# A change to a kernel

A Trainium2 kernel in raw Bass. Each change is traced through the code before it is run; then its result is given, and at the end why.

## The inputs

From the reference program:

~~~python
D_MODEL = 1024
BATCH = 1
SEQ = 512
DEPTH = 2
DEC_BATCH = 8
DEC_SEQ = 8
PAST_LEN = 1024
PAGE_SIZE = 128
N_A = DEPTH // 2
N_B = DEPTH - N_A
DN_HEADS = 6
DN_DK = 128
DN_DV = 128
DN_CONV = 4
DN_CHUNK = 64
DN_QKV = DN_HEADS * (2 * DN_DK + DN_DV)
DN_WIDTH = DN_HEADS * DN_DV
SB_HEADS = 12
SB_DH = 64
SB_WIDTH = SB_HEADS * SB_DH
SB_BIAS_INIT = -9.0
Q_BLOCK = 128
N_MEM = 256
MEM_HEADS = 4
MEM_DH = 64
MEM_WIDTH = MEM_HEADS * MEM_DH
D_FF = 2816
FFN_CONV = 3
EPS = 1e-6
A_DN_COLS = DN_QKV + DN_WIDTH + 2 * DN_HEADS
A_IN_COLS = A_DN_COLS + MEM_WIDTH
A_MIX = DN_WIDTH + MEM_WIDTH
B_IN_COLS = SB_WIDTH + MEM_WIDTH
B_MIX = SB_WIDTH + MEM_WIDTH
kernel_name = "yoco_deltanet_stickbreaking_decoder_step"
~~~

The reference program's inputs, by name, type and shape:

~~~text
x_prompt: float32 [1, 512, 1024]
x_sample: float32 [8, 8, 1024]
mem_prompt: float32 [1, 256, 1024]
cache_k: float32 [80, 128, 12, 64]
cache_v: float32 [80, 128, 12, 64]
page_table: int32 [8, 8]
cache_mem_k: float32 [2, 8, 256, 4, 64]
cache_mem_v: float32 [2, 8, 256, 4, 64]
state_dn: float32 [1, 8, 6, 128, 128]
state_dn_conv: float32 [1, 8, 3, 2304]
state_ffn_conv: float32 [2, 8, 2, 5632]
norm_mix_pre: float32 [2, 1024]
norm_mix_post: float32 [2, 1024]
norm_ffn_pre: float32 [2, 1024]
norm_ffn_post: float32 [2, 1024]
w_in_a: float32 [1, 1024, 3340]
w_out_a: float32 [1, 1024, 1024]
dn_conv_w: float32 [1, 4, 2304]
dn_a_log: float32 [1, 6]
dn_dt_bias: float32 [1, 6]
dn_o_gain: float32 [1, 128]
kv_norm: float32 [1024]
w_kv: float32 [1024, 1536]
w_in_b: float32 [1, 1024, 1024]
w_out_b: float32 [1, 1024, 1024]
sb_bias: float32 [1, 12]
mem_norm: float32 [2, 1024]
w_mem_kv: float32 [2, 1024, 512]
ffn_w_up: float32 [2, 1024, 5632]
ffn_conv_w: float32 [2, 3, 5632]
ffn_conv_b: float32 [2, 5632]
ffn_w_down: float32 [2, 2816, 1024]
~~~

## The kernel

This version passes the check below. Parts that the changes do not touch are left out, as marked.

~~~python
from contextlib import ExitStack
import numpy as np
import concourse.bass as bass
from concourse import mybir
from concourse.alu_op_type import AluOpType as ALU
ACT = mybir.ActivationFunctionType
F32 = mybir.dt.float32
F32R = mybir.dt.float32r
I32 = mybir.dt.int32
AX_X = mybir.AxisListType.X
P = 128
D_MODEL = 1024
KD = D_MODEL // P
SEQ = 512
DEC_B, DEC_T = 8, 8
NS = DEC_B * DEC_T
NT = SEQ + NS
# ... lines 18 to 20 left out
DN_TAPS, FF_TAPS = 4, 3
FF = 2816 // P
SB_H, DH = 12, 64
SBC = SB_H * DH // P
MEMC = 2
N_MEM = 256
# ... lines 27 to 36 left out
NCH = SEQ // P
# ... lines 38 to 41 left out
LEVELS_S = 3
class Steps:
    def __init__(self, sem, names):
        self.sem, self.names, self.n, self.next = sem, names, len(names), 0
    def mark(self, name):
        assert self.names[self.next % self.n] == name, (name, self.names[self.next % self.n])
        self.next += 1
        return 1
    def at(self, name, turn=0):
        return (turn + 1) * self.n + self.names.index(name) + 1
    def skip(self, eng, turn, *names):
        for name in names:
            self.mark(name)
        before = self.at(names[0], turn) - 1
        if before:
            eng.wait_ge(self.sem, before)
        eng.sem_inc(self.sem, len(names))
# ... lines 59 to 78 left out
UNIT_PLAN = [("mem0", 4), ("mem1", 4), ("in_a", QKV + DN_H + MEMC), ("out_a", KD), ("up0", 2 * FF), ("down0", 3 * KD),
             ("k", SBC), ("v", SBC), ("in_b", SBC + MEMC), ("out_b", KD), ("up1", 2 * FF), ("down1", 3 * KD)]
UNITS = dict(UNIT_PLAN)
# ... lines 82 to 86 left out
UNIT0, SPLIT0, X0 = {}, {}, {}
_u = _s = 0
for _name, _n in UNIT_PLAN:
    UNIT0[_name], SPLIT0[_name] = _u, _s
# ... lines 91 to 104 left out
def build(nc, d):
    with ExitStack() as ctx:
        def sb(name, *shape, dt=F32):
            return ctx.enter_context(nc.sbuf_tensor(name, list(shape), dt))
        def sem(name):
            return ctx.enter_context(nc.semaphore(name))
        PB = ctx.enter_context(nc.psum_tensor("PB", [P, 8, 512], F32))
        hT = sb("hT", P, KD, NT)
        at = nc.sbuf_base
        arena = sb("arena", P, ARENA)
        BIG, MIX, XN = (QKV + DN_H), (QKV + DN_H) + KD, (QKV + DN_H) + 2 * KD
        big = arena[:, 0:BIG * NT]
        allv = arena[:, 0:CH * NT].rearrange("p (c n) -> p c n", n=NT)
        mixT, xnT = allv[:, BIG:MIX, :], allv[:, MIX:XN, :]
# ... lines 119 to 123 left out
        mkv = sb("mkv", P, 2, 2, 2, N_MEM)
        mq = sb("mq", P, MEMC, NT)
        qmblk = sb("qmblk", P, MEMC, DEC_B, 4 * DEC_T)
# ... lines 127 to 139 left out
        tok = sb("tok", P, 9, NCH + 1, DN_H)
        small = sb("small", P, 48)
# ... lines 142 to 144 left out
        ones, ident = common[:, 0:P], common[:, P:2 * P]
# ... lines 146 to 155 left out
        PLACE = {"in_a": (Z, R, M), "out_a": (M, R, M), "k": (U, R, M), "in_b": (A, Z, A), "out_b": (M, R, M)}
        for layer in range(2):
            PLACE[f"up{layer}"] = (M, R, M)
            PLACE[f"down{layer}"] = (slice(0, FF), slice(FF, 2 * FF), slice(0, FF))
        AHEAD = 6
        hi_row = [0, 1, *range(18, FF), *range(2, 18)]
        parts = {(p.start, p.stop): nc.alloc_sbuf_tensor_at(f"parts{p.start}_{p.stop}", [P, p.stop - p.start, NT], F32R,
                                                            offset=at + 4 * NT * p.start)
                 for p in (A, R, M, Z, slice(0, FF), slice(FF, 2 * FF))}
        PLACE["v"] = PLACE["k"]
        PLACE = {n: (allv[:, x, :], parts[h.start, h.stop], parts[lo.start, lo.stop]) for n, (x, h, lo) in PLACE.items()}
# ... lines 167 to 173 stand in the diff
        o += 2 * (SEQ + 3)
        raws = kvr[:, o:o + 2 * DEC_B * 11].rearrange("p (a b n) -> p a b n", a=2, b=DEC_B)
        o += 2 * DEC_B * 11
        acc = kvr[:, o:o + 2 * NT].rearrange("p (a n) -> p a n", a=2)
        o += 2 * NT
        gate = kvr[:, o:o + NT]
        kvT = kvr[:, 0:SBC * NT].rearrange("p (c n) -> p c n", c=SBC)
        o = SBC * NT
        vtok = kvr[:, o:o + NCH * SBC * P].rearrange("p (t n) -> p t n", t=NCH)
        o += NCH * SBC * P
# ... lines 184 to 186 left out
        unit_done, evacuated = sem("unit_done"), sem("evacuated")
        mem_loaded, loaded, consts_b = sem("mem_loaded"), sem("loaded"), sem("consts_b")
        sq_ready, sq_summed, rstd_ready, normed = sem("sq_ready"), sem("sq_summed"), sem("rstd_ready"), sem("normed")
        post_sq, post_added, post_summed, scaled = sem("post_sq"), sem("post_added"), sem("post_summed"), sem("scaled")
        tapped = sem("tapped")
        dve_own, act_own, pool_own = sem("dve_own"), sem("act_own"), sem("pool_own")
# ... lines 193 to 200 left out
        mem_in = [sem("mem_in0"), sem("mem_in1")]
        hid = sem("hid")
        n_stored = [0]
        def store(eng, out, src):
            eng.dma_start(out, src).then_inc(stored, 16)
            n_stored[0] += 16
        class Own:
            def __init__(self, s):
                self.sem, self.value = s, 0
            def inc(self):
                self.value += 1
                return 1
        dv, ac, po = Own(dve_own), Own(act_own), Own(pool_own)
# ... lines 214 to 239 left out
        G = range(2)
# ... lines 241 to 244 left out
        def steps(prefix, table):
            return {e: Steps(sem(f"{prefix}_{e}"), names.split()) for e, names in table.items()}
# ... lines 247 to 283 left out
        dn_s = steps("dns", dn_table(LEVELS_S, True))
# ... lines 285 to 289 left out
        def pe_busy(bank_, n):
            for _ in range(n):
                nc.tensor.matmul(PB[:, bank_, 0:2 * P], ones, common[:, :], start=True, stop=True)
# ... lines 293 to 305 left out
        def act_exp(act, dst, n, last):
            last.then_inc(ac.sem, ac.inc())
            act.wait_ge(ac.sem, ac.value)
            nc.scalar.activation(dst[:, 0:n], dst[:, 0:n], ACT.Exp, scale=-0.5).then_inc(rstd_ready, 1)
        def act_stats(act, name, src, n=NT):
            for k in range(KD):
                if k >= 2:
                    act.wait_ge(sq_summed, squares[name] + k - 1)
                nc.scalar.activation(sq[:, k % 2, 0:n], src[:, k, 0:n], ACT.Square).then_inc(sq_ready, 1)
# ... lines 315 to 320 left out
        def dve_apply(dve, stat_name, name, src, dst, n=NT):
# ... lines 322 to 392 left out
        def dve_residual(dve, name, last_unit, then=None):
            src = downv if name.startswith("ffn") else outv
# ... lines 395 to 529 left out
        def act_evac(act, name, place, count, first=0, scale=1.0, func=ACT.Copy, split=True, split_end=True):
            u0 = UNIT0[name] + first
            def turn(i, ahead):
                for k in range(2):
                    act.wait_ge(unit_done, 2 * i + (u0 + k + 1))
                    for dst, src in place(i, k):
                        last = nc.scalar.activation(dst, src, func, scale=scale)
                    last.then_inc(evacuated, 1)
                    if ahead:
                        act_hi(act, name, i, k, first + 2)
# ... lines 540 to 626 left out
        def act_ffn(act, layer, ahead):
            name = f"up{layer}"
            u0, cb, wts = UNIT0[name], conv_base[name], ffw[:, layer, :, :]
            def turn(i):
                for k in range(2):
                    act_hi(act, name, i, k, 2)
                    act.wait_ge(evacuated, 2 * i + (u0 + k + 1))
                    act.wait_ge(pads_ready, 2 * i + (cb + k + 1))
                    act.wait_ge(y_ready, i + (cb // 2 + 1))
                    w = scalar_of(wts, 2 * i + k, 0)
                    nc.scalar.activation(acc[:, k, 0:SEQ], rawp[:, k, 0:SEQ], ACT.Copy, scale=w)
                    nc.scalar.activation(acc[:, k, SEQ:NT].rearrange("p (b t) -> p b t", b=DEC_B), raws[:, k, :, 0:DEC_T],
                                         ACT.Copy, scale=w).then_inc(tapped, 1)
                act.wait_ge(conv_done, 2 * i + (cb + 3))
                nc.scalar.activation(gate, acc[:, 0, :], ACT.Gelu_apprx_tanh,
                                     bias=scalar_of(wts, 2 * i, FF_TAPS)).then_inc(gated, 2)
# ... lines 643 to 646 left out
        def dve_ffn(dve, layer, ahead):
# ... lines 648 to 652 left out
            def turn(i):
                for k in range(2):
                    dve.wait_ge(unit_done, 2 * i + (u0 + k + 1))
                    dve.wait_ge(tail_kept, 2 * i + (cb + k + 1))
                    nc.vector.tensor_tensor(rawp[:, k, pad:pad + HALF], PB[:, k, 0:HALF], rstd_in[:, 0:HALF], ALU.mult)
                    nc.vector.tensor_tensor(rawp[:, k, pad + HALF:pad + SEQ], PB[:, 2 + k, 0:SEQ - HALF],
                                            rstd_in[:, HALF:SEQ], ALU.mult)
                    nc.vector.tensor_tensor(raws[:, k, :, pad:pad + DEC_T],
                                            PB[:, 2 + k, SEQ - HALF:HALF].rearrange("p (b t) -> p b t", b=DEC_B),
                                            rstd_in[:, SEQ:NT].rearrange("p (b t) -> p b t", b=DEC_B),
                                            ALU.mult).then_inc(evacuated, 1)
                    dve_lo(dve, name, i, k, 2)
                    dve.wait_ge(tapped, 2 * i + (tb + k + 1))
                    for tap in range(1, FF_TAPS):
                        w = scalar_of(wts, 2 * i + k, tap)
                        xp, xs = rawp[:, k, tap:tap + SEQ], raws[:, k, :, tap:tap + DEC_T]
                        ap_, as_ = acc[:, k, 0:SEQ], acc[:, k, SEQ:NT].rearrange("p (b t) -> p b t", b=DEC_B)
                        if tap > 1:
                            dve.wait_ge(dv.sem, 2 * i + (base + k + 1))
                        nc.vector.scalar_tensor_tensor(out=ap_, in0=xp, scalar=w, in1=ap_, op0=ALU.mult, op1=ALU.add)
                        last = nc.vector.scalar_tensor_tensor(out=as_, in0=xs, scalar=w, in1=as_, op0=ALU.mult, op1=ALU.add)
                        last.then_inc(dv.sem if tap == 1 else conv_done, 1)
                dve.wait_ge(gated, 2 * i + (cb + 3))
                dve.wait_ge(conv_done, 2 * i + (cb + 4))
                nc.vector.scalar_tensor_tensor(out=row(bigv, i), in0=acc[:, 1, :], scalar=scalar_of(wts, 2 * i + 1, FF_TAPS),
                                               in1=gate, op0=ALU.add, op1=ALU.mult).then_inc(y_ready, 1)
# ... lines 679 to 952 left out
        def dn_act(act, s, c, before, levels, T, sample, cols):
# ... lines 954 to 962 left out
            for g in G:
                wait("pe", f"ss{g}")
                nc.scalar.activation(heads(rq, g, P, T), bank(g, P, T), ACT.Ln, bias=epsc).then_inc(S_, mark(f"lq{g}"))
                nc.scalar.activation(heads(rk, g, P, T), bank(2 + g, P, T), ACT.Ln, bias=epsc).then_inc(S_, mark(f"lk{g}"))
            for g in G:
                wait("act", f"lk{g}")
                nc.scalar.activation(heads(rq, g, P, T), heads(rq, g, P, T), ACT.Exp, scale=-0.5).then_inc(S_, mark(f"rq{g}"))
                nc.scalar.activation(heads(rk, g, P, T), heads(rk, g, P, T), ACT.Exp, scale=-0.5).then_inc(S_, mark(f"rk{g}"))
            for g in G:
                wait("pe", f"gb{g}")
                nc.scalar.activation(heads(eg, g, P, T), bank(4 + g, P, T), ACT.Exp).then_inc(S_, mark(f"eg{g}"))
            for g in G:
                wait("dve", f"ga{g}2")
                nc.scalar.activation(heads(gamT, g, T, T), heads(gamT, g, T, T), ACT.Exp).then_inc(S_, mark(f"ga{g}"))
            for g in G:
                wait("pe", f"t0{g}")
                nc.scalar.activation(heads(Tm, g, T, T), bank(g, T, T), ACT.Copy).then_inc(S_, mark(f"t0{g}"))
            for l in range(1, levels):
                for g in G:
                    wait("pe", f"m{l}_{g}")
                    nc.scalar.activation(heads(M1, g, T, T), bank(g, T, T), ACT.Copy).then_inc(S_, mark(f"m{l}_{g}"))
            if not sample:
                for g in G:
                    wait("pe", f"wt{g}")
                    nc.scalar.activation(heads(WTn, g, P, T), bank(g, P, T), ACT.Copy, scale=-1.0).then_inc(S_, mark(f"wt{g}"))
                for g in G:
                    wait("pe", f"vn{g}")
                    nc.scalar.activation(heads(vnew, g, T, P), bank(2 + g, T, P), ACT.Copy).then_inc(S_, mark(f"vn{g}"))
            else:
                for h in range(DN_H):
                    wait("pe", "wt1" if h == 0 else f"vn{h - 1}")
                    nc.scalar.activation(WTd, bank(h // 3, P, T)[:, h % 3, :].rearrange("p (b t) -> p b t", b=DEC_B),
                                         ACT.Copy, scale=-1.0).then_inc(S_, mark(f"wt{h}"))
                    wait("pe", f"vn{h}")
                    nc.scalar.activation(vnew[0:T, h, :], PB[0:T, 2 + h % 2, 0:P], ACT.Copy).then_inc(S_, mark(f"vn{h}"))
# ... lines 998 to 1000 left out
            for g in G:
                wait("pe", f"os{g}")
                nc.scalar.activation(heads(ro, g, P, T), bank(g, P, T), ACT.Ln, bias=epsc, scale=1.0 / P).then_inc(S_, mark(f"ol{g}"))
            for g in G:
                wait("act", f"ol{g}")
                nc.scalar.activation(heads(ro, g, P, T), heads(ro, g, P, T), ACT.Exp, scale=-0.5).then_inc(S_, mark(f"or{g}"))
        def dn_dve(dve, s, c, before, levels, T, sample, cols, out):
# ... lines 1008 to 1063 left out
            else:
                for h in range(DN_H):
# ... lines 1066 to 1072 left out
                    nc.vector.tensor_tensor(S8[h % 2], S8[h % 2],
                                            eg[:, h, DEC_T - 1:T:DEC_T].unsqueeze(2).to_broadcast([P, DEC_B, P]),
# ... lines 1075 to 1086 left out
        def dn_pool(pool, s, c, before, levels, T, sample, vcols):
# ... lines 1088 to 1093 left out
            def six(m, i):
                return (m.unsqueeze(1).to_broadcast([T, DN_H, T]), tile_of(i, T, ct, 0, DN_H).unsqueeze(2).to_broadcast([T, DN_H, T]))
            a, b = six(cum, 1)
            nc.gpsimd.tensor_tensor(ug[0:T, :, 0:T], a, b, ALU.mult).then_inc(S_, mark("ug"))
            a, b = six(ident[0:T, 0:T], 0)
            nc.gpsimd.tensor_tensor(ib[0:T, :, 0:T], a, b, ALU.mult).then_inc(S_, mark("ib"))
            nc.gpsimd.tensor_copy(vst[:, :, 0:T], vcols).then_inc(S_, mark("vst"))
            for l in range(levels):
                if l == 0:
                    wait("dve", "lb1")
                elif l == 1:
# ... lines 1105 to 1107 left out
                nc.gpsimd.tensor_tensor(BT[0:T, :, 0:T], LT[0:T, :, 0:T],
                                        levelm[l][0:T, 0:T].unsqueeze(1).to_broadcast([T, DN_H, T]),
# ... lines 1110 to 1113 left out
        def dn_cols(c):
            def f(part, g):
                r = bigv[:, DN_H * part + 3 * g:DN_H * part + 3 * g + 3, :]
                return r[:, :, SEQ:NT] if isinstance(c, int) else r[:, :, bass.ds(c * P, P)]
            return f
        def dn_run(eng, e, fn, extra):
            eng.sem_inc(dn_p[e].sem, dn_p[e].n)
            eng.sem_inc(dn_s[e].sem, dn_s[e].n)
# ... lines 1122 to 1242 stand in the diff
                    src = PB[64 * e:64 * e + 64, 6, :].rearrange("p (g f b x) -> p g f b x", g=2, f=MEMC, b=4)
# ... lines 1244 to 1278 stand in the diff
                                          mixT[64 * e:64 * e + 64, 0:SBC, SEQ:NT].rearrange("p c (b t) -> p c b t", b=DEC_B))
            for h in range(4):
# ... lines 1281 to 1291 stand in the diff
        zP, sP = [xs_[:, 0:1280], xs_[:, 1280:2560]], xs_[:, 2560:3840]
        zb = [(0, 0), (1, 0), (2, 0), (1, 384)]
        ON_BANK = [(0,), (1, 3), (2,)]
        PAST = PAGES * P
        zS, sS = membuf[:, 0:ZW], membuf[:, ZW:2 * ZW]
        wT = membuf[:, 2 * ZW:2 * ZW + NC * P].rearrange("p (c r) -> p c r", c=NC)
        oS = membuf[:, 3328:3328 + 2 * P]
        qz = big[:, 12288:12288 + DEC_B * SBC * 32].rearrange("p (b f x) -> p b f x", b=DEC_B, f=SBC)
# ... lines 1300 to 1325 left out
        def pe_head_z(pe, h):
            s = hd["pe"]
            f, half = of_head(h)
            for bank_, js in enumerate(ON_BANK):
                if h:
                    pe.wait_ge(hd["dve"].sem, hd["dve"].at(f"d{bank_}", h - 1))
                for j in js:
                    last = nc.tensor.matmul(region(j), kvT[half, f, j * P:(j + 1) * P], mixT[half, f, j * P:SEQ],
# ... lines 1334 to 1355 left out
        def pe_set_z(pe, k):
            S = st["pe"]
# ... lines 1358 to 1380 left out
        def pe_set_r(pe, k):
            S = st["pe"]
            pe.wait_ge(st["act"].sem, st["act"].at("o1", k))
# ... lines 1384 to 1386 left out
        def pe_set_t(pe, k):
            S = st["pe"]
# ... lines 1389 to 1394 left out
            nc.tensor.transpose(PB[0:NS, 7, 0:P], zS[:, PAST:ZW], ident).then_inc(S.sem, S.mark("t2"))
        def pe_set_a(pe, k, bb):
            S = st["pe"]
# ... lines 1398 to 1445 left out
        def act_head_w(act, h):
            s = hd["act"]
            act.wait_ge(hd["dve"].sem, hd["dve"].at("d2", h))
            nc.scalar.activation(zP[h % 2], zP[h % 2], ACT.Exp).then_inc(s.sem, s.mark("w"))
        def act_head_s(act, h):
            s = hd["act"]
            act.wait_ge(hd["dve"].sem, hd["dve"].at("m", h - 1))
            nc.scalar.activation(sP, sP, ACT.Exp).then_inc(s.sem, s.mark("a"))
            act.wait_ge(s.sem, s.at("a", h - 1))
            nc.scalar.activation(sP, sP, ACT.Ln, bias=onec).then_inc(s.sem, s.mark("l"))
        def act_head_o(act, h):
# ... lines 1457 to 1459 left out
            nc.scalar.activation(mixT[half, f, 0:SEQ], PB[half, 3, :], ACT.Copy).then_inc(s.sem, s.mark("o"))
        def act_set_t(act, k):
            S = st["act"]
            act.wait_ge(st["pe"].sem, st["pe"].at("t0", k))
            nc.scalar.activation(wT[:, 0:4, :], PB[:, 4, :].rearrange("p (c r) -> p c r", c=4),
                                 ACT.Copy).then_inc(S.sem, S.mark("t0"))
            act.wait_ge(st["pe"].sem, st["pe"].at("t2", k))
            nc.scalar.activation(wT[0:NS, PAGES, :], PB[0:NS, 7, 0:P], ACT.Copy).then_inc(S.sem, S.mark("t2"))
        def act_set_m(act, k):
            S = st["act"]
            act.wait_ge(st["pe"].sem, st["pe"].at("r", k + 1))
            pair, f0 = block_of(k, 0)
            for e in range(2):
                half = slice(64 * e, 64 * e + 64)
                for bb in range(2):
                    x = 16 * bb + 8 * e
                    src = PB[half, 6, (2 + bb) * P:(3 + bb) * P]
                    if k % 3 == 1:
                        dst = mixT[half, f0:f0 + 2, SEQ:NT].rearrange("p f (r b t) -> p r b f t", b=2, t=DEC_T)[
                            :, pair:pair + 2, bb, :, :]
                        src = src.rearrange("p (r f x) -> p r f x", r=2, x=32)[:, :, :, x:x + DEC_T]
                    else:
                        dst = mixT[half, 0:4, SEQ + (2 * pair + bb) * DEC_T:SEQ + (2 * pair + bb + 1) * DEC_T]
                        src = src.rearrange("p (f x) -> p f x", x=32)[:, :, x:x + DEC_T]
                    last = nc.scalar.activation(dst, src, ACT.Copy)
            last.then_inc(S.sem, S.mark("m"))
        def act_set_y(act, k):
            S = st["act"]
            bias = sbias[:, k % 3 % 2:k % 3 % 2 + 1]
            for span in range(2):
                act.wait_ge(page_used, gran_no["k", k, 1, span] + 1)
                nc.scalar.activation(zS[:, 512 * span:512 * span + 512], PB[:, 4 + span, :], ACT.Identity,
                                     bias=bias).then_inc(S.sem, S.mark(f"y{span}"))
            act.wait_ge(st["pe"].sem, st["pe"].at("zn", k - 1))
            nc.scalar.activation(zS[:, PAST:ZW], PB[:, 7, 0:NS], ACT.Identity, bias=bias).then_inc(S.sem, S.mark("yn"))
        def act_set_s(act, k):
            S = st["act"]
# ... lines 1497 to 1500 left out
        def act_set_w(act, k):
            S = st["act"]
            act.wait_ge(st["dve"].sem, st["dve"].at("d", k - 1))
            nc.scalar.activation(zS, zS, ACT.Exp).then_inc(S.sem, S.mark("xw"))
        def act_set_o(act, k, bb):
            S = st["act"]
# ... lines 1507 to 1559 left out
        def dve_head_z(dve, h):
# ... lines 1561 to 1569 left out
            dve.wait_ge(s.sem, s.at("e2", h - 1))
# ... lines 1571 to 1575 left out
        def dve_set_t(dve, k):
            S = st["dve"]
            dve.wait_ge(st["pe"].sem, st["pe"].at("t1", k))
            nc.vector.tensor_copy(wT[:, 4:8, :], PB[:, 5, :].rearrange("p (c r) -> p c r", c=4)).then_inc(S.sem, S.mark("t1"))
        def dve_set_k(dve, k):
            S = st["dve"]
# ... lines 1582 to 1586 left out
        def dve_set_s(dve, k):
            S = st["dve"]
            dve.wait_ge(st["act"].sem, st["act"].at("xl", k - 1))
            nc.vector.tensor_tensor(sS, sS, zS, ALU.max).then_inc(S.sem, S.mark("s"))
        def dve_set_c(dve, k):
            S = st["dve"]
# ... lines 1593 to 1595 left out
        def dve_set_d(dve, k):
            S = st["dve"]
            dve.wait_ge(S.sem, S.at("c", k - 1))
            nc.vector.tensor_tensor(zS, zS, sS, ALU.subtract).then_inc(S.sem, S.mark("d"))
        def dve_sb(dve):
            nc.vector.tensor_tensor(pick, pick, biash[:, :].unsqueeze(1).to_broadcast([P, 2, SB_H]),
                                    ALU.mult).then_inc(dv.sem, dv.inc())
            dve.wait_ge(dv.sem, dv.value)
            nc.vector.tensor_reduce(sbias[:, :], pick, AX_X, ALU.add).then_inc(bias_ready, 1)
# ... lines 1605 to 1629 left out
        def pool_queries(pool):
            nc.gpsimd.memset(qz[:, :, :, :], 0.0).then_inc(po.sem, po.inc())
            pool.wait_ge(po.sem, po.value)
            by_pair = qz[:, :, :, :].rearrange("p (r b) f x -> p r b f x", b=2)
            for e in range(2):
                half = slice(64 * e, 64 * e + 64)
                for bb in range(2):
                    src = mixT[half, 0:SBC, SEQ:NT].rearrange("p f (r b t) -> p r b f t", b=2, t=DEC_T)
# ... lines 1638 to 1649 left out
        def act_kv(act):
            for u in range(SBC):
                act_hi(act, "k", 0, u % 2, u // 2 * 2 + 2)
                if u == 1:
                    act.wait_ge(xhi, X0["in_b"])
# ... lines 1655 to 1681 left out
        def _(pe):
# ... lines 1683 to 1699 left out
            for layer in range(2):
                if layer:
# ... lines 1702 to 1704 left out
                    pe_split(pe, "in_b")
# ... lines 1706 to 1715 left out
        def _(act):
            act.sem_inc(gated, 2)
# ... lines 1718 to 1720 left out
            act_stats(act, "mem", mixT, N_MEM)
# ... lines 1722 to 1734 left out
            act_evac(act, "in_a", chunked(mq), 2, first=QKV + DN_H, scale=DH ** -0.5, split=False, split_end=False)
            nc.scalar.preload_act_table_set(EXP_LN)
            act_sums(act)
            act.wait_ge(conv_done, 2 + QKV)
            act.wait_ge(tail_kept, 2 + QKV)
            dn_run(act, "act", dn_act, lambda c: (dn_cols(c),))
# ... lines 1741 to 1747 stand in the diff
            for layer in range(2):
                if layer:
                    act_pre(act, "k", "ffn_post0")
                    act_kv(act)
                    act_mem(act, 1)
                    act_sb(act)
# ... lines 1754 to 1763 left out
                def gated_chunk(c):
                    y0 = 1 + conv_base[f"up{layer}"] // 2
                    act.wait_ge(y_ready, y0 + (c + 1 if c < 18 else FF))
                    if c == AHEAD:
                        act.wait_ge(unit_done, UNIT0[f"down{layer}"])
# ... lines 1769 to 1775 left out
        def _(dve):
            dve.sem_inc(conv_done, 2)
            dve.sem_inc(y_ready, 1)
            mn = [bigv[:, 0:KD, :], bigv[:, KD:2 * KD, :]]
            dve.wait_ge(mem_loaded, MEM_LOADS)
            for layer in range(2):
                dve_apply(dve, "mem", f"mem{layer}", mixT, mn[layer], N_MEM)
# ... lines 1783 to 1789 left out
            dve.wait_ge(evacuated, UNIT0["in_a"] + UNITS["in_a"])
            dve.wait_ge(gated, 2 + QKV)
            dn_run(dve, "dve", dn_dve, lambda c: (dn_cols(c), (lambda g: mixT[:, 3 * g:3 * g + 3, SEQ:NT]) if isinstance(c, int)
                                                 else (lambda g: mixT[:, 3 * g:3 * g + 3, bass.ds(c * P, P)])))
# ... lines 1794 to 1813 left out
        def _(pool):
# ... lines 1815 to 1819 left out
            pool.sem_inc(tail_kept, 2)
# ... lines 1821 to 1832 left out
            pool.wait_ge(unit_done, UNIT0["out_a"])
# ... lines 1834 to 1836 left out
            nc.gpsimd.memset(WTm[:, :, :], 0.0).then_inc(po.sem, po.inc())
            pool.wait_ge(po.sem, po.value)
            dn_run(pool, "pool", dn_pool, lambda c: ((bigv[:, 2 * DN_H:3 * DN_H, SEQ:NT] if isinstance(c, int)
                                                      else bigv[:, 2 * DN_H:3 * DN_H, bass.ds(c * P, P)]),))
            pool.wait_ge(dn_s["dve"].sem, dn_s["dve"].at("oz1"))
            pool_mem(pool, 0)
            for layer in range(2):
                if layer:
                    pool.dma_start(pconst[:, 0:CSB], d["c_sb"]).then_inc(consts_b, 16)
                    pool.wait_ge(evacuated, UNIT0["in_b"] + UNITS["in_b"])
# ... lines 1847 to 1863 left out
        def _(sp):
            def load(s, dst, src):
                sp.dma_start(dst, src).then_inc(s, 16)
# ... lines 1867 to 1872 left out
            def feed(name, first=0, count=None):
                n = UNITS[name] if count is None else count
                def pair(i, first):
                    u0, s0 = UNIT0[name] + first, SPLIT0[name] + first
                    own = first > 0 or not isinstance(i, int)
                    for k in range(2):
                        if (name if own else AFTER.get(name)) in PLAIN:
                            sp.wait_ge(unit_done, 2 * i + (u0 + k - 1))
                        elif u0:
                            sp.wait_ge(lo_ready, 2 * i + (s0 + k - 1))
                        r = 2 * i + (u0 + k)
                        src = d["w8"][r] if isinstance(r, int) else d["w8"][bass.ds(r, 1), :, :].rearrange("a p n -> p (a n)")
                        sp.dma_start(ring[:, k, :], src).then_inc(w_full[k], 16)
# ... lines 1886 to 1906 left out
            sp.wait_ge(evacuated, UNIT0["in_a"])
            store(sp, d["o_mkv"], mkv[:, :, :, :, :].rearrange("p l w c n -> p (l w c n)"))
            feed("out_a", count=2)
            sp.wait_ge(unit_done, UNIT0["out_a"])
            for h in range(2):
                sp.dma_start(S8[h], d["state_dn"][h]).then_inc(s8_in[h], 16)
            sp.wait_ge(dn_p["dve"].sem, dn_p["dve"].at("s5", NCH - 1))
            store(sp, d["o_dns_p"], Sst[:, :, :])
            for h in range(DN_H):
                sp.wait_ge(dn_s["dve"].sem, dn_s["dve"].at(f"sn{h}"))
                sp.dma_start(d["o_dns_s"][h], S8[h % 2]).then_inc(s8_out, 16)
                if h + 2 < DN_H:
                    sp.wait_ge(s8_out, 16 * (h + 1))
                    sp.dma_start(S8[h % 2], d["state_dn"][h + 2]).then_inc(s8_in[h % 2], 16)
            sp.wait_ge(s8_out, 16 * DN_H)
            def mem_load(layer, g):
                km, vm = memkv[g]
                sp.dma_start(km[:, :, :, :].rearrange("p b c m -> p b (c m)"),
                             d["cache_mk"][layer, 4 * g:4 * g + 4].rearrange("b p n -> p b n")).then_inc(mem_in[g], 16)
                sp.dma_start(vm[:, :, :, :].rearrange("p b c m -> p b (c m)"),
                             d["cache_mv"][layer, 4 * g:4 * g + 4].rearrange("b p n -> p b n")).then_inc(mem_in[g], 16)
            mem_load(0, 0)
            sp.wait_ge(dn_s["dve"].sem, dn_s["dve"].at("oz1"))
# ... lines 1930 to 1936 left out
            def page_number(at):
                return sp.value_load(pages[0:1, at:at + 1])
# ... lines 1939 to 1942 left out
            def page_loads(n):
# ... lines 1944 to 1948 left out
                if n >= SLOTS:
                    sp.wait_ge(page_used, n - SLOTS + 1)
                for x in range(gran_pages[n]):
                    at = (2 * (pair + x // 4) + bb) * PAGES + 4 * span + x % 4
                    page = page_at[at] if at in page_at else page_number(at)
                    sp.dma_start(to[:, x, :], cache[bass.ds(page, 1), :, f0 * P:f0 * P + wide].rearrange(
                        "a p n -> p (a n)")).then_inc(page_in[n % SLOTS], 16)
            feed("in_b")
            sp.wait_ge(evacuated, UNIT0["in_b"])
            sp.wait_ge(v_read, SBC)
            sp.dma_start(d["o_k"], kvT[:, :, :]).then_inc(kv_stored, 16)
            sp.dma_start(d["o_v"], vtok[:, :, :]).then_inc(kv_stored, 16)
            sp.dma_start(d["o_vs"], vnew64[0:NS, :]).then_inc(kv_stored, 16)
            sp.wait_ge(unit_done, UNIT0["out_b"])
            mem_load(1, 0)
            mem_load(1, 1)
            feed("out_b", count=2)
# ... lines 1966 to 1972 stand in the diff
                    keep_pages(block_of(k, 0)[0])
                page_loads(n)
            feed("out_b", first=2, count=KD - 2)
            feed("up1")
            feed("down1")
            for k in range(0, KD, 2):
                sp.wait_ge(hid, HID["ffn_post1"] - KD + k + 2)
                store(sp, d["o_y"][k:k + 2].rearrange("c p n -> p c n"), hT[:, k:k + 2, :])
            sp.wait_ge(kv_stored, 16 * 3)
            sp.wait_ge(stored, n_stored[0])
def kernel(**inputs):
# ... lines 1984 to 2005 left out
    parts = {"mem0": x["w_mem_kv"][0], "mem1": x["w_mem_kv"][1],
             "in_a": np.concatenate([wa[:, :zcols], wa[:, zcols + 2 * DN_H:]], 1), "out_a": x["w_out_a"][0],
             "up0": halves(x["ffn_w_up"][0]), "v": x["w_kv"][:, SBC * P:], "k": x["w_kv"][:, :SBC * P], "in_b": wb, "out_b": x["w_out_b"][0],
# ... lines 2009 to 2014 left out
    arrays = {
        "xT": A(np.concatenate([x["x_prompt"].reshape(SEQ, -1), x["x_sample"].reshape(NS, -1)]).T.reshape(nu, P, NT)),
        "memT": A(x["mem_prompt"][0].T.reshape(nu, P, N_MEM)),
# ... lines 2018 to 2056 left out
    mv = mkv[:, :, 1].transpose(1, 2, 0, 3).reshape(2, 1, N_MEM, 4, DH)
# ... lines 2058 to 2062 left out
~~~

## The check

Each version is built for the chip and then run in the instruction-level simulator with its race detector on. The run must end, and the outputs must be finite and agree with the reference within bounds. A version can fail by a data race, a semaphore race, a deadlock, NaN or inf, wrong values, a read of memory that it has not written, or a refusal by the build. The simulator fills memory that was never written with NaN and refuses most reads of bytes that still belong to an earlier tile. The race detector takes semaphore waits and drains, with what follows from them, as order. Queue order serves between TensorE's matmuls and transposes, except in the row-tile case below; on another engine it does not order a compute instruction's write after an earlier compute instruction's read, whatever the distance. It also counts as data races, when nothing orders them, two engines on one PSUM bank and 32-partition quadrant, reads included; two matmuls from different row tiles of one tiling mode into one bank and quadrant; and two Pool instructions in which different Q7 cores both read or both write the same 16 partitions, the cores being counted from each operand's start partition. A wait on an engine's compute instruction covers its earlier compute instructions. Most reads of SBUF or PSUM bytes last written under another tensor's name are refused, padding included.

## Change 1, to the kernel above

~~~diff
--- before.py
+++ after.py
@@ -167,7 +167,7 @@
         outv = allv[:, A, :]
         downv = allv[:, 2 * FF:2 * FF + KD, :]
         epsc, alog, dtb, ogain = small[:, 0:1], small[:, 1:7], small[:, 7:13], small[:, 13:14]
-        nalog, vmax, vsum, vrec = small[:, 14:20], small[:, 20:24], small[:, 24:28], small[:, 28:32]
+        nalog = small[:, 14:20]
         onec = small[:, 32:33]
         o = KVR - (2 * (SEQ + 3) + 2 * DEC_B * 11 + 3 * NT)
         rawp = kvr[:, o:o + 2 * (SEQ + 3)].rearrange("p (a n) -> p a n", a=2)
@@ -1122,121 +1122,127 @@
             with eng.Fori(0, NCH) as c:
                 fn(eng, dn_p, c, (dn_p, c - 1), LEVELS, P, False, *extra(c))
             fn(eng, dn_s, NCH, (dn_p, NCH - 1), LEVELS_S, NS, True, *extra(NCH))
-        ma = {}
-        for layer in range(2):
-            ma[layer] = (steps(f"map{layer}", dict(
-                pe="tr sc av", act="tc e0 e1 e2 e3 o", dve="mx rc pn", pool="st")),
-                steps(f"mas{layer}", dict(pe="sc tr av tv", act="e0 e1 tc oc o0 o1", dve="mx rc pn", pool="qz")))
         xs_ = xflat
-        prob = xs_[:, 0:1024].rearrange("p (h m) -> p h m", h=4)
-        probT = xs_[:, 1024:2048].rearrange("p (x t) -> p x t", x=8)
-        mqst = xs_[:, 2048:2048 + MEMC * P].rearrange("p (c t) -> p c t", c=MEMC)
+        prob = [xs_[:, i * 1024:(i + 1) * 1024].rearrange("p (h m) -> p h m", h=4) for i in range(2)]
+        probT = [xs_[:, i * 1024:(i + 1) * 1024].rearrange("p (x t) -> p x t", x=8) for i in range(2, 4)]
+        vmax, vsum, vrec = ([small[:, o_:o_ + 4], small[:, o_ + 13:o_ + 17]] for o_ in (20, 24, 28))
+        m_asked, m_scored, m_maxed, m_exped, m_scaled = (sem(f"m_{n}") for n in ("asked", "scored", "maxed", "exped", "scaled"))
+        m_turned, m_copied, m_mixed, m_out = (sem(f"m_{n}") for n in ("turned", "copied", "mixed", "out"))
+        m_moved, m_back = sem("m_moved"), sem("m_back")
+        def nth(layer, t):
+            return (NCH + 1) * layer + t + 1
         memkv = [(a[:, 0:2048].rearrange("p (b c m) -> p b c m", b=4, c=MEMC),
                   a[:, 2048:4096].rearrange("p (b c f) -> p b c f", b=4, c=2)) for a in (membuf, big[:, 7168:11264])]
         def pe_mem(pe, layer):
-            sp_, ss_ = ma[layer]
             mk, mv = mkv[:, layer, 0, :, :], mkv[:, layer, 1, :, :]
-            s, S = sp_, sp_["pe"]
             def scores(t):
-                pe.wait_ge(s["pool"].sem, s["pool"].at("st", t))
+                if t >= 2:
+                    pe.wait_ge(m_exped, nth(layer, t - 2))
                 for x in range(4):
                     e, f = x // 2, x % 2
-                    last = nc.tensor.matmul(PB[:, e, f * N_MEM:(f + 1) * N_MEM], mqst[64 * e:64 * e + 64, f, :],
+                    last = nc.tensor.matmul(PB[:, 2 * (t % 2) + e, f * N_MEM:(f + 1) * N_MEM],
+                                            mq[64 * e:64 * e + 64, f, t * P:(t + 1) * P],
                                             mk[64 * e:64 * e + 64, f, :], start=True, stop=True)
-                last.then_inc(S.sem, S.mark("sc"))
-            def turn(t, end):
-                pe.wait_ge(s["dve"].sem, s["dve"].at("pn", t))
-                for x in range(8):
-                    last = nc.tensor.transpose(PB[:, 2 + x // 4, (x % 4) * P:(x % 4 + 1) * P],
-                                               prob[:, x // 2, (x % 2) * P:(x % 2 + 1) * P], ident)
-                last.then_inc(S.sem, S.mark("tr"))
-                if end:
-                    S.skip(pe, t, "sc")
-                else:
-                    scores(t + 1)
-                pe.wait_ge(s["act"].sem, s["act"].at("tc", t))
+                last.then_inc(m_scored, 1)
+            def sample_scores():
+                pe.wait_ge(m_asked, layer + 1)
+                pe.wait_ge(m_exped, nth(layer, NCH - 2))
+                for g in G:
+                    pe.wait_ge(mem_in[g], 32 * (layer + 1))
+                    for b in range(4):
+                        for f in range(MEMC):
+                            last = nc.tensor.matmul(PB[32 * b:32 * b + 32, g, 0:N_MEM], qmblk[:, f, 4 * g + b, :],
+                                                    memkv[g][0][:, b, f, :], start=f == 0, stop=f == MEMC - 1)
+                last.then_inc(m_scored, 1)
+            def turn(t):
+                pe.wait_ge(m_scaled, nth(layer, t))
+                if t:
+                    pe.wait_ge(m_copied, nth(layer, t - 1))
+                for x in range(8 if t < NCH else 4):
+                    last = nc.tensor.transpose(PB[:, 4 + x // 4, (x % 4) * P:(x % 4 + 1) * P],
+                                               prob[t % 2][:, x // 2, (x % 2) * P:(x % 2 + 1) * P], ident)
+                last.then_inc(m_turned, 1)
+            def mixed(t):
+                pe.wait_ge(m_copied, nth(layer, t))
+                if t >= 2:
+                    pe.wait_ge(m_out, nth(layer, t - 2))
                 for x in range(4):
                     e, f = x // 2, x % 2
                     h = 2 * f + e
                     for mc in range(2):
-                        last = nc.tensor.matmul(PB[64 * e:64 * e + 64, 6, f * P:(f + 1) * P],
-                                                mv[:, mc, h * DH:(h + 1) * DH], probT[:, 2 * x + mc, :],
+                        last = nc.tensor.matmul(PB[64 * e:64 * e + 64, 6 + t % 2, f * P:(f + 1) * P],
+                                                mv[:, mc, h * DH:(h + 1) * DH], probT[t % 2][:, 2 * x + mc, :],
                                                 start=mc == 0, stop=mc == 1)
-                last.then_inc(S.sem, S.mark("av"))
-                if not end:
-                    pe_busy(7, 8)
-            S.skip(pe, -1, "tr")
+                last.then_inc(m_mixed, 1)
+            def sample_mixed():
+                pe.wait_ge(m_copied, nth(layer, NCH))
+                for g in G:
+                    for mc in range(2):
+                        for b in range(4):
+                            last = nc.tensor.matmul(PB[32 * b:32 * b + 32, 2 + g, 0:MEMC * P],
+                                                    probT[0][:, 2 * g + mc, 32 * b:32 * b + 32], memkv[g][1][:, b, mc, :],
+                                                    start=mc == 0, stop=mc == 1)
+                last.then_inc(m_mixed, 1)
+                pe.wait_ge(m_moved, layer + 1)
+                for x in range(4):
+                    last = nc.tensor.transpose(PB[:, 6, x * P:(x + 1) * P], prob[0][:, 2 + x // 2, x % 2 * P:(x % 2 + 1) * P],
+                                               ident)
+                last.then_inc(m_back, 1)
+            if layer:
+                pe.wait_ge(evacuated, UNIT0["in_b"] + UNITS["in_b"])
+            else:
+                pe.wait_ge(dn_s["dve"].sem, dn_s["dve"].at("oz1"))
             scores(0)
-            S.skip(pe, -1, "av")
-            with pe.Fori(0, NCH - 1) as t:
-                turn(t, False)
-            turn(NCH - 1, True)
-            s = ss_
-            pe.sem_inc(s["pe"].sem, s["pe"].n)
-            pe.wait_ge(s["pool"].sem, s["pool"].at("qz"))
-            pe.wait_ge(sp_["act"].sem, sp_["act"].at("o", NCH - 1))
-            for g in G:
-                pe.wait_ge(mem_in[g], 32 * (layer + 1))
-                for b in range(4):
-                    for f in range(MEMC):
-                        last = nc.tensor.matmul(PB[32 * b:32 * b + 32, g, 0:N_MEM], qmblk[:, f, 4 * g + b, :],
-                                                memkv[g][0][:, b, f, :], start=f == 0, stop=f == MEMC - 1)
-            last.then_inc(s["pe"].sem, s["pe"].mark("sc"))
-            pe.wait_ge(s["dve"].sem, s["dve"].at("pn"))
-            for x in range(4):
-                last = nc.tensor.transpose(PB[:, 2, x * P:(x + 1) * P], prob[:, x // 2, x % 2 * P:(x % 2 + 1) * P], ident)
-            last.then_inc(s["pe"].sem, s["pe"].mark("tr"))
-            pe.wait_ge(s["act"].sem, s["act"].at("tc"))
-            for g in G:
-                for mc in range(2):
-                    for b in range(4):
-                        last = nc.tensor.matmul(PB[32 * b:32 * b + 32, 4 + g, 0:MEMC * P],
-                                                probT[:, 2 * g + mc, 32 * b:32 * b + 32], memkv[g][1][:, b, mc, :],
-                                                start=mc == 0, stop=mc == 1)
-            last.then_inc(s["pe"].sem, s["pe"].mark("av"))
-            pe.wait_ge(s["act"].sem, s["act"].at("oc"))
-            for x in range(4):
-                last = nc.tensor.transpose(PB[:, 6, x * P:(x + 1) * P], prob[:, 2 + x // 2, x % 2 * P:(x % 2 + 1) * P], ident)
-            last.then_inc(s["pe"].sem, s["pe"].mark("tv"))
+            scores(1)
+            for t in range(NCH):
+                if t + 2 < NCH:
+                    scores(t + 2)
+                elif t + 2 == NCH:
+                    sample_scores()
+                turn(t)
+                if t:
+                    mixed(t - 1)
+            turn(NCH)
+            mixed(NCH - 1)
+            sample_mixed()
         def act_mem(act, layer):
-            s, ss_ = ma[layer]
-            S = s["act"]
-            def turn(t, now, after):
-                if now:
-                    act.wait_ge(s["pe"].sem, s["pe"].at("tr", t))
-                    nc.scalar.activation(probT[:, :, :], PB[:, 2:4, :].rearrange("p a (x t) -> p (a x) t", t=P),
-                                         ACT.Copy).then_inc(S.sem, S.mark("tc"))
+            def exped(t):
+                act.wait_ge(m_maxed, nth(layer, t))
+                if t >= 2:
+                    act.wait_ge(m_turned, nth(layer, t - 2))
+                for h in range(4 if t < NCH else 2):
+                    src = (PB[:, 2 * (t % 2) + h // 2, (h % 2) * N_MEM:(h % 2 + 1) * N_MEM] if t < NCH
+                           else PB[:, h, 0:N_MEM])
+                    last = nc.scalar.activation(prob[t % 2][:, h, :], src, ACT.Exp, bias=vmax[t % 2][:, h:h + 1],
+                                                accum_out=vsum[t % 2][:, h:h + 1])
+                last.then_inc(m_exped, 1)
+            def copied(t):
+                act.wait_ge(m_turned, nth(layer, t))
+                if t >= 2:
+                    act.wait_ge(m_mixed, nth(layer, t - 2))
+                if t < NCH:
+                    nc.scalar.activation(probT[t % 2][:, :, :], PB[:, 4:6, :].rearrange("p a (x t) -> p (a x) t", t=P),
+                                         ACT.Copy).then_inc(m_copied, 1)
                 else:
-                    S.skip(act, t, "tc")
-                if after:
-                    act.wait_ge(s["dve"].sem, s["dve"].at("mx", t + 1))
-                    for h in range(4):
-                        nc.scalar.activation(prob[:, h, :], PB[:, h // 2, (h % 2) * N_MEM:(h % 2 + 1) * N_MEM], ACT.Exp,
-                                             bias=vmax[:, h:h + 1], accum_out=vsum[:, h:h + 1]).then_inc(S.sem, S.mark(f"e{h}"))
-                else:
-                    S.skip(act, t, "e0", "e1", "e2", "e3")
-                if now:
-                    act.wait_ge(s["pe"].sem, s["pe"].at("av", t))
-                    nc.scalar.activation(mixT[:, 6:8, bass.ds(t * P, P)], PB[:, 6, 0:2 * P].rearrange("p (f t) -> p f t", f=2),
-                                         ACT.Copy).then_inc(S.sem, S.mark("o"))
-                else:
-                    S.skip(act, t, "o")
-            turn(-1, False, True)
-            with act.Fori(0, NCH - 1) as t:
-                turn(t, True, True)
-            turn(NCH - 1, True, False)
-            s = ss_
-            act.sem_inc(s["act"].sem, s["act"].n)
-            act.wait_ge(s["dve"].sem, s["dve"].at("mx"))
-            for g in G:
-                nc.scalar.activation(prob[:, g, :], PB[:, g, 0:N_MEM], ACT.Exp, bias=vmax[:, g:g + 1],
-                                     accum_out=vsum[:, g:g + 1]).then_inc(s["act"].sem, s["act"].mark(f"e{g}"))
-            act.wait_ge(s["pe"].sem, s["pe"].at("tr"))
-            nc.scalar.activation(probT[:, 0:4, :], PB[:, 2, :].rearrange("p (x t) -> p x t", x=4),
-                                 ACT.Copy).then_inc(s["act"].sem, s["act"].mark("tc"))
-            act.wait_ge(s["pe"].sem, s["pe"].at("av"))
-            nc.scalar.activation(prob[:, 2:4, :], PB[:, 4:6, 0:N_MEM], ACT.Copy).then_inc(s["act"].sem, s["act"].mark("oc"))
-            act.wait_ge(s["pe"].sem, s["pe"].at("tv"))
+                    nc.scalar.activation(probT[0][:, 0:4, :], PB[:, 4, :].rearrange("p (x t) -> p x t", x=4),
+                                         ACT.Copy).then_inc(m_copied, 1)
+            def put(t):
+                act.wait_ge(m_mixed, nth(layer, t))
+                nc.scalar.activation(mixT[:, 6:8, t * P:(t + 1) * P],
+                                     PB[:, 6 + t % 2, 0:2 * P].rearrange("p (f t) -> p f t", f=2), ACT.Copy).then_inc(m_out, 1)
+            exped(0)
+            exped(1)
+            for t in range(NCH):
+                copied(t)
+                if t:
+                    put(t - 1)
+                if t + 2 <= NCH:
+                    exped(t + 2)
+            copied(NCH)
+            put(NCH - 1)
+            act.wait_ge(m_mixed, nth(layer, NCH))
+            nc.scalar.activation(prob[0][:, 2:4, :], PB[:, 2:4, 0:N_MEM], ACT.Copy).then_inc(m_moved, 1)
+            act.wait_ge(m_back, layer + 1)
             for e in range(2):
                 for f in range(MEMC):
                     h = 2 * f + e
@@ -1244,35 +1250,32 @@
                     last = nc.scalar.activation(
                         mixT[64 * e:64 * e + 64, 6 + f, SEQ:NT].rearrange("p (g b t) -> p g b t", g=2, b=4),
                         src[:, :, f, :, 8 * h:8 * h + 8], ACT.Copy)
-                last.then_inc(s["act"].sem, s["act"].mark(f"o{e}"))
+            last.then_inc(m_out, 1)
         def dve_mem(dve, layer):
-            s, ss_ = ma[layer]
-            dve.sem_inc(s["dve"].sem, s["dve"].n)
-            with dve.Fori(0, NCH) as t:
-                dve.wait_ge(s["pe"].sem, s["pe"].at("sc", t - 1))
-                nc.vector.tensor_reduce(vmax, PB[:, 0:2, :].rearrange("p a (e m) -> p (a e) m", e=2), AX_X, ALU.max,
-                                        negate=True).then_inc(s["dve"].sem, s["dve"].mark("mx"))
-                dve.wait_ge(s["act"].sem, s["act"].at("e3", t - 1))
-                nc.vector.reciprocal(vrec, vsum).then_inc(s["dve"].sem, s["dve"].mark("rc"))
-                dve.wait_ge(s["dve"].sem, s["dve"].at("rc", t))
-                nc.vector.tensor_tensor(prob, prob, vrec.unsqueeze(2).to_broadcast([P, 4, N_MEM]),
-                                        ALU.mult).then_inc(s["dve"].sem, s["dve"].mark("pn"))
-            s = ss_
-            dve.sem_inc(s["dve"].sem, s["dve"].n)
-            dve.wait_ge(s["pe"].sem, s["pe"].at("sc"))
-            nc.vector.tensor_reduce(vmax[:, 0:2], PB[:, 0:2, 0:N_MEM], AX_X, ALU.max, negate=True).then_inc(
-                s["dve"].sem, s["dve"].mark("mx"))
-            dve.wait_ge(s["act"].sem, s["act"].at("e1"))
-            nc.vector.reciprocal(vrec[:, 0:2], vsum[:, 0:2]).then_inc(s["dve"].sem, s["dve"].mark("rc"))
-            dve.wait_ge(s["dve"].sem, s["dve"].at("rc"))
-            nc.vector.tensor_tensor(prob[:, 0:2, :], prob[:, 0:2, :], vrec[:, 0:2].unsqueeze(2).to_broadcast([P, 2, N_MEM]),
-                                    ALU.mult).then_inc(s["dve"].sem, s["dve"].mark("pn"))
+            def maxed(t):
+                dve.wait_ge(m_scored, nth(layer, t))
+                if t >= 2:
+                    dve.wait_ge(m_exped, nth(layer, t - 2))
+                if t < NCH:
+                    nc.vector.tensor_reduce(vmax[t % 2], PB[:, 2 * (t % 2):2 * (t % 2) + 2, :].rearrange("p a (e m) -> p (a e) m", e=2),
+                                            AX_X, ALU.max, negate=True).then_inc(m_maxed, 1)
+                else:
+                    nc.vector.tensor_reduce(vmax[0][:, 0:2], PB[:, 0:2, 0:N_MEM], AX_X, ALU.max, negate=True).then_inc(m_maxed, 1)
+            def scaled(t):
+                n = 4 if t < NCH else 2
+                dve.wait_ge(m_exped, nth(layer, t))
+                nc.vector.reciprocal(vrec[t % 2][:, 0:n], vsum[t % 2][:, 0:n]).then_inc(dv.sem, dv.inc())
+                dve.wait_ge(dv.sem, dv.value)
+                nc.vector.tensor_tensor(prob[t % 2][:, 0:n, :], prob[t % 2][:, 0:n, :],
+                                        vrec[t % 2][:, 0:n].unsqueeze(2).to_broadcast([P, n, N_MEM]),
+                                        ALU.mult).then_inc(m_scaled, 1)
+            maxed(0)
+            maxed(1)
+            for t in range(NCH + 1):
+                scaled(t)
+                if t + 2 <= NCH:
+                    maxed(t + 2)
         def pool_mem(pool, layer):
-            s, ss_ = ma[layer]
-            pool.sem_inc(s["pool"].sem, s["pool"].n)
-            pool.sem_inc(ss_["pool"].sem, ss_["pool"].n)
-            nc.gpsimd.tensor_copy(mqst, mq[:, :, 0:P]).then_inc(s["pool"].sem, s["pool"].mark("st"))
-            pool.wait_ge(s["pool"].sem, s["pool"].at("st", 0))
             if layer:
                 for e in range(2):
                     nc.gpsimd.tensor_copy(qblk[64 * e:64 * e + 64, :, :, 8 * e:8 * e + 8],
@@ -1281,11 +1284,7 @@
                 e = h % 2
                 last = nc.gpsimd.tensor_copy(qmblk[64 * e:64 * e + 64, h // 2, :, 8 * h:8 * h + 8],
                                              mq[64 * e:64 * e + 64, h // 2, SEQ:NT].rearrange("p (b t) -> p b t", b=DEC_B))
-            last.then_inc(ss_["pool"].sem, ss_["pool"].mark("qz"))
-            pool.wait_ge(ss_["pool"].sem, ss_["pool"].at("qz"))
-            with pool.Fori(1, NCH) as t:
-                pool.wait_ge(s["pe"].sem, s["pe"].at("sc", t - 2))
-                nc.gpsimd.tensor_copy(mqst, mq[:, :, bass.ds(t * P, P)]).then_inc(s["pool"].sem, s["pool"].mark("st"))
+            last.then_inc(m_asked, 1)
         hd = steps("hd", dict(pe="c0 c1 c2 z0 z1 z2 v", act="w a l o", dve="d0 d1 d2 e0 e1 e2 m x"))
         st = steps("st", dict(pe="r t0 t1 t2 zn a0 a1", act="t0 t2 m y0 y1 yn xe xl o0 xw o1", dve="t1 k n s c d"))
         zoff = [0, 512, 896, 1152]
@@ -1741,7 +1740,7 @@
             act_mem(act, 0)
             act_hi(act, "out_a", 0, 0)
             act.wait_ge(dn_s["dve"].sem, dn_s["dve"].at("oz1"))
-            act.wait_ge(ma[0][1]["act"].sem, ma[0][1]["act"].at("o1"))
+            act.wait_ge(m_out, nth(0, NCH))
             act_xhi(act, "out_a", lambda c: None)
             act_hi(act, "out_a", 0, 1)
             act_out(act, "out_a", "mix_post0")
@@ -1966,7 +1965,7 @@
             keep_pages(0)
             for n in range(3):
                 page_loads(n)
-            sp.wait_ge(ma[1][1]["pe"].sem, ma[1][1]["pe"].at("av"))
+            sp.wait_ge(m_mixed, nth(1, NCH))
             for n in range(3, len(grans)):
                 kind, k, bb, span = grans[n]
                 if kind == "k" and k > 1 and k != 4 and (bb, span) == (0, 0):
~~~

### Trace

1. The hunks, in order.
- Hunk 1: `vmax`, `vsum`, `vrec` leave the `small` unpacking; `nalog` stays.
- Hunk 2: the `ma` step semaphores and `mqst` go. `prob` and `probT` become pairs in `xs_[0:4096]`, the statistics pairs in `small`. Eleven `m_*` semaphores and `nth` are added. `pe_mem` and `act_mem` are unrolled: scores in banks 0-3, transposes 4-5, mixes 6-7, sample mix 2-3.
- Hunk 3: the last ACT copy increments `m_out`; `dve_mem` is unrolled and uses `dv.sem`; the first `mqst` copy and Pool's `st` wait go.
- Hunk 4: `m_asked` replaces `qz`; Pool's wait on `qz` and the `mqst` loop go.
- Hunks 5, 6: ACT waits on `m_out` 5, SP on `m_mixed` 10.

2. Layout. `vmax` takes 20:24 and 33:37, `vsum` 24:28 and 37:41, `vrec` 28:32 and 41:45. All miss `onec` (32:33) and fit 48 columns. `xs_` use grows to 4096, against 3840 in `sP`. The definition of `xflat` is left out, and other users of `xs_[2304:4096]` or `small[33:45]` may be too.

3. Counts. NCH = 4, so `nth(layer, t)` = 5·layer + t + 1. Each of scored, maxed, exped, scaled, turned, copied and mixed gets four prompt increments and one sample increment per layer. `m_out` gets four `put` plus the final copy. `m_asked`, `m_moved`, `m_back` get one. Each has one incrementing engine, so each wait value names one instruction. `m_out` 5 is the final copy of layer 0 (old `o1`); `m_mixed` 10 is the sample mix of layer 1 (old `av`). `dv.inc()` and `dv.value` move together at build time.

4. Can the queues lock?
- PE: sc0 sc1 sc2 tr0 sc3 tr1 mx0 scS tr2 mx1 tr3 mx2 tr4 mx3 mxS back.
- ACT: e0 e1 c0 e2 c1 p0 e3 c2 p1 e4 c3 p2 c4 p3 moved final.
- DVE: m0 m1 s0 m2 s1 m3 s2 m4 s3 s4.

sc2 needs e0, which needs m0. tr0 needs s0. e2 needs m2 and tr0. sc3 needs e1. tr1 needs s1 and c0. p0 needs mx0, which needs c0. scS needs e2, `m_asked` and `mem_in`. tr2 needs s2 (behind m3, which needs sc3) and c1. e4 needs m4 and tr2. tr3 needs s3 (e3) and c2. tr4 needs s4 and c3. c4 needs tr4 and mx2. mxS needs c4. Every need lies earlier in a consistent order, so there is no cycle.

5. PSUM banks 0-3. `scores(t)` writes banks 2(t%2)+e after `pe.wait_ge(m_exped, nth(layer, t - 2))`; `exped` itself waited on `m_maxed`, so both readers are finished. Row tile e=0 goes to banks 0 or 2, e=1 to banks 1 or 3: no bank gets two row tiles. scS writes banks 0, 1 after e2. DVE `maxed(t)` and ACT `exped(t)` on one bank are ordered by `m_maxed`. mxS writes banks 2, 3 after c4, which covers e3 on ACT. The `moved` copy waits `m_mixed` 5.

6. Banks 4-7. `turn(t)` waits c(t-1), the last reader of 4-5. `mixed(2)` into bank 6 waits `m_out` 1 (p0); `mixed(3)` into bank 7 waits `m_out` 2 (p1). The final transposes into bank 6 wait `m_moved`, which covers p2 and p3. In mxS the `start=mc == 0` matmuls sit in four separate quadrants of a bank; the Trainium skill, "PSUM — Partial Sum Buffer", states that groups in different quadrants are independent.

7. SBUF pairs. `vmax[t%2]` is rewritten after e(t-2). `prob[t%2]` and `vsum[t%2]` are rewritten by `exped(t)` after `m_turned` of t-2, which followed `m_scaled` of t-2. `vrec[t%2]` is a same-engine write after a read; `dve.wait_ge(m_exped, nth(layer, t))` reaches s(t-2) through tr(t-2), which orders it. `probT[t%2]` waits mx(t-2). `prob[0][:, 2:4]` is rewritten after `m_mixed` 5, later than tr2. The sample trip reads only columns 0:2 of the statistics and `probT[0][:, 0:4]`, all written by e4, s4 and c4.

8. Entry. PE now reads `mq` directly, a static 64 × 128 fp32 SBUF slice. ACT writes `mq` in `act_evac` before `dn_run`; `oz1` in layer 0 and `evacuated` at `UNIT0["in_b"] + UNITS["in_b"]` in layer 1 are the waits Pool made before. sc1 now writes banks 2, 3 behind that wait alone; late readers of those banks in layer 1 would be in lines left out.

9. Pool's removed waits. Two go: `pool.wait_ge(..., at("st", 0))` before the half copies and `pool.wait_ge(..., at("qz"))` after them. The copies into `qmblk[64 * e:64 * e + 64, ...]` with e = 1 (h = 1, 3), and into `qblk` in layer 1, start at partition 64. By the check's counting, cores 0-3 read and write partitions 64-127 there, while an instruction starting at partition 0 uses cores 4-7. The check words this by partitions, not bytes. The old waits fit that reading: they stood between full-width `mqst` copies and half copies that share no byte with them. The Trainium skill, "GPSIMD Engine Reference", warns that consecutive Pool instructions are no barrier between cores.

10. Is the side before the copies ordered? In layer 0 `pool.wait_ge(po.sem, po.value)` and `oz1` precede; whether `oz1` follows the last `BT` write depends on lines left out. In layer 1 only the `evacuated` wait is printed. Among the half copies, one partition range always has the same cores, so they do not clash.

11. Is the side after ordered? `pool_mem` now ends on `last.then_inc(m_asked, 1)`, and only PE waits on `m_asked`. In `pool_mem` no Pool wait covers the h = 3 copy any more. The printed Pool routine of the layer 1 attention, `pool_queries`, opens with `nc.gpsimd.memset(qz[:, :, :, :], 0.0)` on all 128 partitions and no wait ahead of it; its `po` wait comes after. Behind `pool_mem(pool, 1)`, core 4 writes partitions 64-79 of `qz` while core 0 may still write partitions 64-79 of `qmblk`. The `evacuated` wait precedes `m_asked` and cannot order the pair. The call order stands in lines 1847 to 1863, left out. On the printed lines the wait that closed this has been removed and none replaces it.

12. Weighing. Steps 3 to 7 close the deadlock, semaphore, PSUM and pair-buffer questions with printed waits, and no printed line gives a refusal. The one open fault is step 11: a missing order, which does not depend on the schedule once the full-width memset follows the half copies. A wait in the omitted Pool lines would remove it, so it is likely rather than certain. The overlaps of steps 2 and 8 rank below it. The forecast is a data race between Pool instructions after `pool_mem`, most likely in layer 1.

Verdict before the run: it fails with a data race (chance of passing: 42 in 100).

### Result

The version failed with a data race.

~~~text
RaceCondition: Serialization hazard (Pool instruction with Q7 core 0 writing SBUF partitions 64-79 then Pool instruction with Q7 core 4 writing SBUF partitions 64-79): the earlier instruction is Pool instruction #296 and engine Pool is only synchronized with Pool instructions through #287 when the current instruction issues; two Q7 cores both reading, or both writing, the same 16 SBUF partitions at the same time can corrupt data and hang the Pool engine (seen on trn2 hardware). Make the Pool engine wait for the earlier instruction's completion before it issues the current one.
Earlier instruction:
I-8655 :  PL TensorCopy out=[dt.float32@qmblk_set+33048:[[512, 64], [32, 8], [1, 8]]] in=[dt.float32@mq_set+74816:[[1152, 64], [1, 64]]]  update:S[m_asked]++1
Current instruction:
I-8656 :  PL Memset out=[dt.float32@arena_set+12288:[[30336, 128], [1, 1536]]] mode=Const constant=0  update:S[pool_own]++1
~~~

## Trying a fix

Step 11 found it: earlier #296 is the h = 3 copy into `qmblk` from partition 64 (core 0), and current I-8656 is the `qz` memset (core 4), both writing partitions 64-79. Pool, synchronized only through #287, must wait on `m_asked` for #296 again.

~~~diff
--- before.py
+++ after.py
@@ -1286,4 +1286,5 @@
                                              mq[64 * e:64 * e + 64, h // 2, SEQ:NT].rearrange("p (b t) -> p b t", b=DEC_B))
             last.then_inc(m_asked, 1)
+            pool.wait_ge(m_asked, layer + 1)
         hd = steps("hd", dict(pe="c0 c1 c2 z0 z1 z2 v", act="w a l o", dve="d0 d1 d2 e0 e1 e2 m x"))
         st = steps("st", dict(pe="r t0 t1 t2 zn a0 a1", act="t0 t2 m y0 y1 yn xe xl o0 xw o1", dve="t1 k n s c d"))
~~~

Each layer adds one to `m_asked`, so the waits ask for 1 and 2, and each covers the earlier half copies. Pool waits on its own already issued copy, so no cycle arises, and the second increment follows the first. No memory is added. What remains is a later layer 1 fault the stop hid, such as the larger use of `xs_` or the entry of banks 2 and 3; a pass is likelier. Chance of passing: 77 in 100.

The patched version passed the check.

The pass confirms the cause: with Pool waiting for the copies' completion, the reported pair is ordered and the check finds nothing further, though the patched version was not run on a chip. The patch cures the fault. It gives up the overlap of the last half copies with Pool's next instructions in layer 1; the unrolled pipeline of the change stays. The failing run reported nothing on layer 0's copies before it stopped in layer 1; a patch with the wait in layer 1 alone was not run.

## Why change 1 failed

In two unordered Pool instructions, different Q7 cores may not both read or both write the same 16 partitions, shared bytes or not: the check and the message give the rule. Before the change `pool.wait_ge(ss_["pool"].sem, ss_["pool"].at("qz"))` protected the two instructions.

The message reports corruption and hangs on trn2. The Trainium skill, "GPSIMD Engine Reference", confirms that consecutive Pool instructions are no barrier between cores; this kernel was not run on a chip.

The trace in hindsight. Step 11, which decided the forecast, holds: it named both instructions, both cores and the partitions. Two details elsewhere are wrong. Step 9 counts two removed Pool waits, but the diff removes a third, on PE's `sc` in the `mqst` loop; from t = 2 it too was ordered behind the h = 3 copy, through PE's wait on `st`. The last sentence of step 7 credits all the sample statistics to e4, s4 and c4, but m4 writes `vmax[0][:, 0:2]`.

Step 11 rested on left-out lines for the call order; the message shows that order, and that no wait on the copy came before the memset. Steps 2, 8 and 10 also rested on left-out lines. The patched version adds one wait and keeps the larger `xs_` range, the new `small` columns, the early write of banks 2 and 3, and the missing `st` wait before the half copies, so the check objects to none of them. That settles nothing about the chip.

To carry over. When a rewrite drops a wait of Pool, on its own semaphore or on another engine's, compare the start partitions of the Pool instructions on either side of it. If different cores both read or both write the same 16 partitions, as in a copy starting at partition 64 and then a 128-partition write, Pool must first wait for the earlier instruction's completion, directly or through another engine, even when the two share no bytes.
